# A change to a kernel

A Trainium2 kernel in Tile. Each change is traced through the code before it is run; then its result is given, and at the end why.

## The inputs

From the reference program:

~~~python
D_MODEL = 1024
BATCH = 1
SEQ = 512
DEPTH = 2
DEC_BATCH = 8
DEC_SEQ = 1
PAST_LEN = 4096
PAGE_SIZE = 128
N_META = 16
N_EVEN = (DEPTH + 1) // 2
N_ODD = DEPTH // 2
A_HEADS = 4
A_DK = 128
A_DV = 128
A_W = A_HEADS * A_DK
B_HEADS = 8
B_N = 64
B_W = B_HEADS * B_N
B_DECAY_LORA = 64
B_AAA_LORA = 64
B_GATE_LORA = 128
B_PROJ = 3 * B_W + B_DECAY_LORA + B_AAA_LORA + B_GATE_LORA
EVEN_PROJ = 4 * A_W + B_PROJ
EVEN_MIX = A_W + B_W
RWKV_GN_EPS = 64e-5
C_HEADS = 4
C_DK = 128
C_DV = 256
C_KW = C_HEADS * C_DK
C_VW = C_HEADS * C_DV
C_GATE_LORA = 16
C_GATE_TAU = 16.0
ODD_PROJ = 2 * C_KW + 2 * C_VW + C_GATE_LORA
D_FF = 2816
CHUNK = 32
RMS_EPS = 1e-6
kernel_name = 'hgrn2_rwkv7_gla_macaron_step'
~~~

The reference program's inputs, by name, type and shape:

~~~text
x_prompt: float32 [1, 512, 1024]
x_sample: float32 [8, 1, 1024]
state_hgrn: float32 [1, 8, 4, 128, 128]
state_rwkv: float32 [1, 8, 8, 64, 64]
state_rwkv_shift: float32 [1, 8, 1792]
state_gla: float32 [1, 8, 4, 128, 256]
meta_tokens: float32 [16, 1024]
norm_ffn1: float32 [2, 1024]
ffn1_gate: float32 [2, 1024, 2816]
ffn1_up: float32 [2, 1024, 2816]
ffn1_down: float32 [2, 2816, 1024]
norm_mix: float32 [2, 1024]
even_w_in: float32 [1, 1024, 3840]
hgrn_lb: float32 [1, 512]
hgrn_norm: float32 [1, 512]
rwkv_mu: float32 [1, 1792]
rwkv_w0: float32 [1, 512]
rwkv_w2: float32 [1, 64, 512]
rwkv_a0: float32 [1, 512]
rwkv_a2: float32 [1, 64, 512]
rwkv_g2: float32 [1, 128, 512]
rwkv_kk: float32 [1, 512]
rwkv_ka: float32 [1, 512]
rwkv_rk: float32 [1, 512]
rwkv_ln_w: float32 [1, 512]
rwkv_ln_b: float32 [1, 512]
even_w_out: float32 [1, 1024, 1024]
odd_w_in: float32 [1, 1024, 3088]
gla_gate_up: float32 [1, 16, 512]
gla_gate_b: float32 [1, 512]
gla_norm: float32 [1, 256]
odd_w_out: float32 [1, 1024, 1024]
norm_ffn2: float32 [2, 1024]
ffn2_gate: float32 [2, 1024, 2816]
ffn2_up: float32 [2, 1024, 2816]
ffn2_down: float32 [2, 2816, 1024]
final_norm: float32 [1024]
~~~

## The kernel

This version passes the check below. Parts that the changes do not touch are left out, as marked.

~~~python
import math
from contextlib import ExitStack, contextmanager
from itertools import chain
import numpy as np
import concourse.bass as bass
import concourse.tile as tile
from concourse import mybir
from concourse._compat import with_exitstack
F32 = mybir.dt.float32
F32R = mybir.dt.float32r
U8 = mybir.dt.uint8
AF = mybir.ActivationFunctionType
ALU = mybir.AluOpType
AX = mybir.AxisListType
T = 536
TP = 528
PARTS = [(0, 272), (272, 536)]
NM = 16
NB = 8
D = 1024
NK = 8
DFF = 2816
FT = 22
EPS = 1e-6
GN_EPS = 64e-5
DECAY_C = math.exp(-0.5)
CHUNKS = [(0, 16)] + [(16 + 64 * j, 64) for j in range(8)]
LEVELS = [1, 2, 4, 8, 16, 32, 64]
VECS = [
    ("norm_ffn1", 16), ("norm_mix", 16), ("norm_ffn2", 16), ("final_norm", 8),
    ("hgrn_lb", 4), ("hgrn_norm", 4), ("rwkv_mu", 14), ("rwkv_w0", 4), ("rwkv_a0", 4),
    ("rwkv_kk", 4), ("rwkv_ka", 4), ("rwkv_rk", 4), ("rwkv_ln_w", 4), ("rwkv_ln_b", 4),
    ("gla_gate_b", 4), ("gla_norm", 2),
]
VROW = {}
_r = 0
for _n, _c in VECS:
    VROW[_n] = _r
    _r += _c
NVEC = _r
NT = 6
NBD = 4
HRATE = 0.6
WPRIO = 0
CF_ID, CF_ONE, CF_BONE, CF_MG, CF_II, CF_RM, CF_END = 0, 128, 256, 384, 896, 1152, 1688
CU_R, CU_G, CU_END = 0, 6 * 256, 6 * 256 + 8 * 128
def const_arrays():
    p = np.arange(128)
    h, t = p // 64, p % 64
    same = h[:, None] == h[None, :]
    row, col = t[:, None], t[None, :]
    eye = np.eye(128, dtype=np.float32)
    cf = np.zeros((128, CF_END), np.float32)
    cf[:, CF_ID:CF_ID + 128] = eye
    cf[:, CF_ONE:CF_ONE + 128] = 1.0
    cf[:, CF_BONE:CF_BONE + 128] = same
    up_strict = same & (row < col)
    up_incl = row <= np.arange(64)[None, :]
    cf[:, CF_MG:CF_MG + 512] = np.concatenate(
        [same & (col < row), up_strict, up_incl, up_strict, up_incl], axis=1)
    cf[:, CF_II:CF_II + 256] = np.concatenate([eye, eye], axis=1)
    rm = np.ones((T,), np.float32)
    for c0, _ in CHUNKS:
        rm[c0] = 0.0
    rm[TP:] = 0.0
    cf[:, CF_RM:CF_RM + T] = rm[None, :]
    cu = np.zeros((128, CU_END), np.float32)
    for i, b in enumerate(LEVELS[:6]):
        low = same & (row // (2 * b) == col // (2 * b)) & ((row // b) % 2 == 1) & ((col // b) % 2 == 0)
        cu[:, CU_R + 256 * i:CU_R + 256 * i + 256] = np.concatenate([low, low.T], axis=1)
    s, u = p[:, None], p[None, :]
    cu[:, CU_G:CU_G + 128] = s == u
    for i, b in enumerate(LEVELS):
        m = (s // (2 * b) == u // (2 * b)) & ((u // b) % 2 == 1) & ((s // b) % 2 == 0)
        cu[:, CU_G + 128 * (i + 1):CU_G + 128 * (i + 2)] = m
    return cf, cu
@with_exitstack
def trunk(ctx, tc, A, O):
    nc = tc.nc
    P = 128
    cnt = [0]
    def til(pool, shape, tag, dt=F32, bufs=None):
        cnt[0] += 1
        kw = {} if bufs is None else {"bufs": bufs}
        return pool.tile(shape, dt, tag=tag, name=f"{tag}_{cnt[0]}", **kw)
    cst = ctx.enter_context(tc.tile_pool(name="cst", bufs=1))
    act = ctx.enter_context(tc.tile_pool(name="act", bufs=1))
    wpool = ctx.enter_context(tc.tile_pool(name="wpool", bufs=3))
    dram = ctx.enter_context(tc.tile_pool(name="dram", bufs=2, space=bass.MemoryType.DRAM))
    rings = {}
    @contextmanager
    def psum(**sizes):
        with ExitStack() as es:
            for tag, n in sizes.items():
                rings[tag] = es.enter_context(tc.tile_pool(name=f"ps{tag}", bufs=n, space=bass.MemoryType.PSUM))
            yield
    def bank(tag="m"):
        return til(rings[tag], [P, 512], tag)
    cf = til(cst, [P, CF_END], "cf")
    cu = til(cst, [P, CU_END], "cu", U8)
    ident = cf[:, CF_ID:CF_ID + P]
    ones = cf[:, CF_ONE:CF_ONE + P]
    bones = cf[:, CF_BONE:CF_BONE + P]
# ... lines 104 to 110 left out
    def vec(name, i):
        r = VROW[name] + i
        return vcol[:, r:r + 1]
    def wide(lhsT, rhs, fn, parts=PARTS, tag="m"):
        for a, b in parts:
            ps = bank(tag)
            nc.tensor.matmul(ps[:, :b - a], lhsT, rhs[:, a:b], start=True, stop=True)
            fn(ps[:, :b - a], slice(a, b))
    X = {}
    npool = ctx.enter_context(tc.tile_pool(name="npool", bufs=1))
    def sum_to_rstd(acc, scale, lhs, out):
        wide(lhs, acc, lambda ps, sl: nc.scalar.activation(out[:, sl], ps, AF.Sqrt, bias=epst[:, 0:1], scale=scale))
        nc.vector.reciprocal(out, out)
    def squares(tiles):
        acc = None
        for ap in tiles:
            if acc is None:
                acc = til(npool, [P, T], "acc")
                nc.scalar.activation(acc, ap, AF.Square)
            else:
                sq = til(npool, [P, T], "sq")
                nc.scalar.activation(sq, ap, AF.Square)
                nc.vector.tensor_add(acc, acc, sq)
        return acc
    def norm_split(name, l, sl=slice(0, T)):
        for k in range(NK):
            g = vec(name, 8 * l + k)
            x = X['x'][:, k, sl]
            nc.scalar.activation(hh[:, k, sl], x, AF.Copy, scale=g)
            nc.vector.scalar_tensor_tensor(hl[:, k, sl], x, g, hh[:, k, sl].bitcast(F32), ALU.mult, ALU.subtract)
    def norm_rstd():
        acc = squares([X['x'][:, k] for k in range(NK)])
        rstd = til(npool, [P, T], "rstd", bufs=2)
        sum_to_rstd(acc, 1.0 / D, ones, rstd)
        return rstd
    def norm_in(name, l):
        norm_split(name, l)
        return norm_rstd()
    def unit(w, r0, c0, nk):
        raw = til(wpool, [P, NK, P], "raw", bufs=2)
        hi = til(wpool, [P, NK, P], "whi", F32R, bufs=2)
        lo = til(wpool, [P, NK, P], "wlo", F32R, bufs=2)
        nc.sync.dma_start(raw[:, :nk], w[r0:r0 + nk * P, c0:c0 + P].rearrange("(k p) m -> p k m", p=P))
        with tc.high_priority(WPRIO):
            nc.scalar.copy(hi[:, :nk], raw[:, :nk])
            nc.vector.tensor_sub(lo[:, :nk], raw[:, :nk], hi[:, :nk].bitcast(F32))
        return hi, lo
    def dense(u, nk, rh, rl, fn, parts=PARTS):
        hi, lo = u
        for a, b in parts:
            ps = bank("d")
            o = ps[:, :b - a]
            for k in range(nk):
                h, l = rh(k)[:, a:b], rl(k)[:, a:b]
                nc.tensor.matmul(o, hi[:, k], h, start=(k == 0), stop=False)
                nc.tensor.matmul(o, hi[:, k], l, start=False, stop=False)
                nc.tensor.matmul(o, lo[:, k], h, start=False, stop=(k == nk - 1))
            fn(o, slice(a, b))
    def proj(w, c0, fn, parts=PARTS, u=None):
        dense(u or unit(w, 0, c0, NK), NK, lambda k: hh[:, k], lambda k: hl[:, k], fn, parts)
    def scaled(out, rstd):
        return lambda ps, sl: nc.vector.tensor_mul(out[:, sl], ps, rstd[:, sl])
    def ffn(l, pre, rstd, first=None, done=None):
        wg, wu, wd = A[f"{pre}_gate"][l], A[f"{pre}_up"][l], A[f"{pre}_down"][l]
        with tc.tile_pool(name="ffn", bufs=2) as fp:
            for k0, k1 in ((0, 8), (8, 16), (16, 22)):
# ... lines 177 to 191 left out
                for m in range(NK):
                    def add(ps, sl, xv=X['x'][:, m]):
                        nc.vector.scalar_tensor_tensor(xv[:, sl], ps, 0.5, xv[:, sl], ALU.mult, ALU.add)
                    dense(unit(wd, 128 * k0, 128 * m, nk), nk, lambda k: hid[k][0], lambda k: hid[k][1], add)
                    if done is not None and k1 == FT:
                        done(m)
    def mix_out(w, part):
        for m in range(NK):
            xv = X['x'][:, m]
            proj(w, 128 * m, lambda ps, sl: nc.vector.tensor_add(xv[:, sl], ps, xv[:, sl]), [part])
            yield
    def gla_core(hp, q, k, f, vs, emit_o, s_out, hb):
        nv = len(vs)
        W = 128 * nv
        acc = til(hp, [P, 4, P], "acc", bufs=hb)
# ... lines 207 to 261 left out
        S = [None]
# ... lines 263 to 267 left out
        for c in range(4):
            pkc = bank()
            nc.tensor.matmul(pkc[:, :W], ktm[:, c], vt[:, c], start=True, stop=True)
            s2 = til(hp, [P, W], "S", bufs=5 * hb)
            nc.vector.scalar_tensor_tensor(s2, S[-1], dch[:, c:c + 1], pkc[:, :W], ALU.mult, ALU.add)
            S.append(s2)
        nc.sync.dma_start(s_out, S[-1])
        yield
        for i in range(nv):
            vsl = slice(128 * i, 128 * i + 128)
# ... lines 278 to 282 left out
            for c in range(4):
                nc.tensor.matmul(ov[:, c], vt[:, c, vsl], acc[:, c], start=True, stop=False)
                nc.tensor.matmul(ov[:, c], S[c + 1][:, vsl], q[:, NM + P * c:NM + P * c + P], start=False, stop=True)
            emit_o(i, oc, slice(NM, TP))
            yield
    def gla_step(hp, q, k, f, vs, emit_o, st_in, st_out, hb, nb):
        nv = len(vs)
        W = 128 * nv
        vtm = til(hp, [NB, W], "vsm", bufs=hb)
        pv = bank()
        for i in range(nv):
            nc.tensor.transpose(pv[0:NB, 128 * i:128 * i + 128], vs[i][:, TP:T], ident)
        nc.scalar.copy(vtm, pv[0:NB, :W])
        dv = til(dram, [NB, W], f"dv{nv}")
        nc.sync.dma_start(dv, vtm)
        dvf = dv.rearrange("b w -> (b w)")
        po = bank()
        for b0 in range(0, NB, nb):
            full = [P, nb, W]
            bs = slice(TP + b0, TP + b0 + nb)
            vb = til(hp, full, "vb", bufs=hb)
            nc.sync.dma_start(vb.rearrange("p b w -> p (b w)"), dvf[b0 * W:(b0 + nb) * W].partition_broadcast(P))
            st = til(hp, full, "st", bufs=hb)
            nc.sync.dma_start(st, st_in[b0:b0 + nb].rearrange("b k v -> k b v"))
            nc.gpsimd.tensor_mul(vb, vb, k[:, bs].unsqueeze(2).to_broadcast(full))
            nc.vector.tensor_mul(st, st, f[:, bs].unsqueeze(2).to_broadcast(full))
            nc.vector.tensor_add(st, st, vb)
            nc.sync.dma_start(st_out[b0:b0 + nb].rearrange("b k v -> k b v"), st)
            for b in range(nb):
                for i in range(nv):
                    c = NB * i + b0 + b
                    nc.tensor.matmul(po[:, c:c + 1], st[:, b, 128 * i:128 * i + 128],
                                     q[:, TP + b0 + b:TP + b0 + b + 1], start=True, stop=True)
            yield
        for i in range(nv):
            emit_o(i, po[:, NB * i:NB * i + NB], slice(TP, T))
    def even_mixer(rstd, xd, left):
        w_in = A["even_w_in"][0]
        c0 = 2048
        right = ExitStack()
        mx = right.enter_context(tc.tile_pool(name="mx", bufs=1, side="right"))
        g2 = til(mx, [P, 512], "g2")
        lg = til(mx, [P, T], "lg")
        shl = til(mx, [P, 14, 9], "shl")
        R = [dict(sl=til(mx, [P, 4, T], f"sl{p}"), r=til(mx, [P, T], f"r{p}"), wc=til(mx, [P, 9], f"wc{p}"))
             for p in range(4)]
        oa = [til(mx, [P, T], f"oa{h}") for h in range(4)]
        nc.scalar.dma_start(g2, A["rwkv_g2"][0])
        with psum(d=4, m=4):
            with tc.tile_pool(name="etmp", bufs=1, side="right") as tmp:
                rwkv_in(tmp, rstd, w_in, c0, g2, lg, shl, R)
        with psum(d=2, m=2, w=4):
            pb = right.enter_context(tc.tile_pool(name="pb", bufs=1, side="right"))
            he = ExitStack()
            hp = he.enter_context(tc.tile_pool(name="hp", bufs=1))
            th = hgrn_thread(hp, rstd, w_in, oa)
            tw = waves(pb, R)
            state = {"h": True}
            late = None
            credit = 0.0
            def late_steps():
                hgrn_norm(oa)
                yield
                for p in range(4):
                    yield from rpost(pb, p, R[p], g2, lg, 0)
            xp = None
            for w in tw:
                if state["h"]:
                    credit += HRATE
                    while credit >= 1.0 and state["h"]:
                        credit -= 1.0
                        if next(th, None) is None:
                            state["h"] = False
                            he.close()
                            xp = left.enter_context(tc.tile_pool(name="xp1", bufs=1))
                            enter(xp, xd)
                elif w >= 6:
                    if late is None:
                        late = late_steps()
                    next(late, None)
            if state["h"]:
                for _ in th:
                    pass
                he.close()
                xp = left.enter_context(tc.tile_pool(name="xp1", bufs=1))
                enter(xp, xd)
            if late is None:
                late = late_steps()
            for _ in late:
                pass
            for p in (0, 2):
                gens = [rpost(pb, i, R[i], g2, lg, 1) for i in (p, p + 1)]
                while gens:
                    gens = [g for g in gens if next(g, 0) is None]
            for part in PARTS:
                for _ in mix_out(A["even_w_out"][0], part):
                    pass
                norm_split("norm_ffn2", 0, slice(*part))
        right.close()
    def hgrn_norm(oa):
        acc = squares(oa)
        ro = til(npool, [P, T], "rstd", bufs=2)
        sum_to_rstd(acc, 1.0 / 512, ones, ro)
        for k in range(4):
            nc.vector.tensor_mul(oa[k], oa[k], ro)
            gcol = vec("hgrn_norm", k)
            nc.scalar.activation(hh[:, k], oa[k], AF.Copy, scale=gcol)
            nc.vector.scalar_tensor_tensor(hl[:, k], oa[k], gcol, hh[:, k].bitcast(F32), ALU.mult, ALU.subtract)
    def hgrn_thread(hp, rstd, w_in, oa):
        lb = til(hp, [P, 4], "lb")
        oml = til(hp, [P, 4], "oml")
        l4 = vcol[:, VROW["hgrn_lb"]:VROW["hgrn_lb"] + 4]
        pe = til(hp, [P, 4], "pe")
        nc.vector.tensor_sub(pe, l4, l4)
        nc.scalar.activation(pe, pe, AF.Exp)
        rs = til(hp, [P, 4], "rs")
        nc.vector.reciprocal(rs, pe)
        nc.vector.tensor_mul(pe, pe, rs)
        nc.vector.tensor_sub(lb, pe, pe)
        nc.vector.tensor_scalar(oml, lb, -1.0, 1.0, ALU.mult, ALU.add)
        for h in range(4):
            q = til(hp, [P, T], "hq")
            proj(w_in, 128 * h, lambda ps, sl: nc.vector.scalar_tensor_tensor(
                q[:, sl], ps, 128.0 ** -0.5, rstd[:, sl], ALU.mult, ALU.mult))
            yield 1
            f = til(hp, [P, T], "hf")
            k = til(hp, [P, T], "hk")
            proj(w_in, 512 + 128 * h, scaled(f, rstd))
            nc.scalar.activation(k, f, AF.Sigmoid, scale=-1.0)
            nc.scalar.activation(f, f, AF.Sigmoid)
            nc.vector.tensor_scalar(f, f, oml[:, h:h + 1], lb[:, h:h + 1], ALU.mult, ALU.add)
            nc.scalar.activation(k, k, AF.Copy, scale=oml[:, h:h + 1])
            yield 1
            v = til(hp, [P, T], "hv")
            proj(w_in, 1024 + 128 * h, scaled(v, rstd))
            sv = til(hp, [P, T], "dlev", bufs=1)
            nc.scalar.activation(sv, v, AF.Sigmoid)
            nc.vector.tensor_mul(v, v, sv)
            yield 1
            ga = oa[h]
            proj(w_in, 1536 + 128 * h, scaled(ga, rstd))
            nc.scalar.activation(ga, ga, AF.Sigmoid)
            yield 1
            def emit_o(i, ps, sl):
                nc.vector.tensor_mul(oa[h][:, sl], ps, oa[h][:, sl])
            gens = [gla_step(hp, q, k, f, [v], emit_o, A["state_hgrn"][0, :, h], O["hgrn_sample"][0, :, h], 1, 4),
                    gla_core(hp, q, k, f, [v], emit_o, O["hgrn_prompt"][0, 0, h], 1)]
            while gens:
                gens = [g for g in gens if next(g, 0) is None]
                yield 1
    def rwkv_in(tmp, rstd, w_in, c0, g2, lg, shl, R):
        def tt():
            return til(tmp, [P, T], "t", bufs=NT)
        w2a2 = til(tmp, [P, 512], "w2a2")
        nc.scalar.dma_start(w2a2[0:64], A["rwkv_w2"][0])
        nc.scalar.dma_start(w2a2[64:128], A["rwkv_a2"][0])
        lw = til(tmp, [P, T], "lw")
        shp = til(tmp, [P, 14, NB], "shp")
        pst = bank()
        for m in range(14):
            if m % 4 == 0:
                shr = til(tmp, [NB, 512], "t", bufs=NT)
                w = min(512, 1792 - P * m)
                nc.scalar.dma_start(shr[:, :w], A["state_rwkv_shift"][0, :, P * m:P * m + w])
            nc.tensor.transpose(pst[:, NB * m:NB * m + NB], shr[:, P * (m % 4):P * (m % 4) + P], ident[0:NB, 0:NB])
        nc.scalar.copy(shp, pst[:, :14 * NB].rearrange("p (m b) -> p m b", b=NB))
        def shifted(m, out):
            pb = til(tmp, [P, T + 1], "pb", bufs=2)
            nc.gpsimd.memset(pb[:, 0:1], 0.0)
            proj(w_in, c0 + 128 * m, scaled(pb[:, 1:T + 1], rstd))
            nc.scalar.copy(shl[:, m], pb[:, TP:T + 1])
            df = tt()
            nc.gpsimd.tensor_sub(df[:, 0:TP], pb[:, 0:TP], pb[:, 1:TP + 1])
            nc.gpsimd.tensor_sub(df[:, TP:T], shp[:, m], pb[:, TP + 1:T + 1])
            nc.vector.scalar_tensor_tensor(out, df, vec("rwkv_mu", m), pb[:, 1:T + 1], ALU.mult, ALU.add)
        def prep(p):
            Q = R[p]
            r, bt, k, v, at, wc = Q["r"], Q["sl"][:, 0], Q["sl"][:, 1], Q["sl"][:, 2], Q["sl"][:, 3], Q["wc"]
            ws = til(tmp, [P, NB], "ws", bufs=2)
            shifted(p, r)
            shifted(4 + p, k)
            shifted(8 + p, v)
            ch = slice(128 * p, 128 * p + 128)
            sg = tt()
            wide(w2a2[0:64, ch], lw[0:64],
                 lambda ps, sl: nc.scalar.activation(sg[:, sl], ps, AF.Sigmoid, bias=vec("rwkv_w0", p)))
            a = tt()
            wide(w2a2[64:128, ch], lw[64:128],
                 lambda ps, sl: nc.scalar.activation(a[:, sl], ps, AF.Sigmoid, bias=vec("rwkv_a0", p)))
            sq = tt()
            nc.scalar.activation(sq, k, AF.Square, scale=vec("rwkv_kk", p))
            nm = tt()
            wide(bones, sq, lambda ps, sl: nc.scalar.activation(nm[:, sl], ps, AF.Sqrt))
            nc.vector.tensor_scalar_max(nm, nm, 1e-12)
            nc.vector.reciprocal(nm, nm)
            nc.vector.scalar_tensor_tensor(nm, k, vec("rwkv_kk", p), nm, ALU.mult, ALU.mult)
            cum = tt()
            nc.vector.tensor_tensor_scan(cum, rmask, sg, 0.0, ALU.mult, ALU.add)
            nc.vector.tensor_sub(sg, cum, sg)
            nc.scalar.activation(sg, sg, AF.Exp, scale=-DECAY_C)
            nc.vector.scalar_tensor_tensor(at, nm, -1.0, sg, ALU.mult, ALU.mult)
            w = sg
            nc.scalar.activation(w, cum, AF.Exp, scale=-DECAY_C)
            nc.scalar.activation(cum, cum, AF.Exp, scale=DECAY_C)
            nc.scalar.copy(ws, w[:, TP:T])
            nc.scalar.copy(wc[:, 0:1], w[:, 15:16])
            nc.scalar.copy(wc[:, 1:9], w[:, 16:TP].rearrange("p (c t) -> p c t", t=64)[:, :, 63])
            nc.gpsimd.memset(w[:, TP:T], 1.0)
            nc.gpsimd.memset(cum[:, TP:T], 1.0)
            nc.vector.tensor_mul(bt, nm, a)
            nc.vector.tensor_mul(bt, bt, cum)
            nc.vector.tensor_scalar(a, a, -1.0, vec("rwkv_ka", p), ALU.add, ALU.mult)
            nc.vector.scalar_tensor_tensor(k, a, 1.0, k, ALU.add, ALU.mult)
            nc.vector.tensor_mul(k, k, cum)
            nc.vector.tensor_mul(r, r, w)
            return ws
        def rsample(p, ws):
            Q = R[p]
            r, bt, k, v, at = Q["r"], Q["sl"][:, 0], Q["sl"][:, 1], Q["sl"][:, 2], Q["sl"][:, 3]
            sm = til(tmp, [NB, 5, P], "smp")
            p1, p2 = bank(), bank()
            srcs = [at[:, TP:T], ws, bt[:, TP:T], k[:, TP:T], r[:, TP:T]]
            for i, s in enumerate(srcs):
                dst = p1[0:NB, 128 * i:128 * i + 128] if i < 4 else p2[0:NB, 0:128]
                nc.tensor.transpose(dst, s, ident)
            nc.scalar.copy(sm[:, 0:4], p1[0:NB, :].rearrange("b (v c) -> b v c", v=4))
            nc.scalar.copy(sm[:, 4], p2[0:NB, 0:128])
            dr = til(dram, [2, 5, NB, 64], "dr")
            for h in range(2):
                nc.sync.dma_start(dr[h].rearrange("v b j -> b v j"), sm[:, :, 64 * h:64 * h + 64])
            def bc(i):
                t = til(tmp, [P, NB, 64], "u", bufs=3)
                for h in range(2):
                    src = dr[h, i].rearrange("b j -> (b j)").partition_broadcast(64)
                    nc.sync.dma_start(t[64 * h:64 * h + 64].rearrange("p b j -> p (b j)"), src)
                return t
            full = [P, NB, 64]
            st = til(tmp, full, "u", bufs=3)
            nc.sync.dma_start(st, A["state_rwkv"][0, :, 2 * p:2 * p + 2].rearrange("b h i j -> (h i) b j"))
            sa = til(tmp, [P, NB], "ssa", bufs=2)
            m = bc(0)
            nc.gpsimd.tensor_mul(m, st, m)
            nc.vector.tensor_reduce(sa, m, AX.X, ALU.add)
            w_ = bc(1)
            nc.gpsimd.tensor_mul(st, st, w_)
            b_ = bc(2)
            nc.gpsimd.tensor_mul(b_, b_, sa.unsqueeze(2).to_broadcast(full))
            nc.gpsimd.tensor_add(st, st, b_)
            k_ = bc(3)
            nc.gpsimd.tensor_mul(k_, k_, v[:, TP:T].unsqueeze(2).to_broadcast(full))
            nc.gpsimd.tensor_add(st, st, k_)
            nc.sync.dma_start(O["rwkv_sample"][0, :, 2 * p:2 * p + 2].rearrange("b h i j -> (h i) b j"), st)
            r_ = bc(4)
            nc.gpsimd.tensor_mul(r_, st, r_)
            nc.vector.tensor_reduce(at[:, TP:T], r_, AX.X, ALU.add)
        shifted(12, lw)
        shifted(13, lg)
        nc.scalar.activation(lw[0:64], lw[0:64], AF.Tanh)
        nc.scalar.activation(lg, lg, AF.Sigmoid)
        W = {}
        for p in range(4):
            W[p] = prep(p)
            if p > 0:
                rsample(p - 1, W[p - 1])
        rsample(3, W[3])
        for g in range(4):
            ms = range(4 * g, min(4 * g + 4, 14))
            psh = bank()
            for i, m in enumerate(ms):
                nc.tensor.transpose(psh[0:9, 128 * i:128 * i + 128], shl[:, m], ident)
            sho = til(tmp, [9, 512], "t", bufs=NT)
            w = 128 * len(ms)
            nc.scalar.copy(sho[:, :w], psh[0:9, :w])
            nc.sync.dma_start(O["shift_prompt"][0, :, 512 * g:512 * g + w], sho[0:1, :w])
            nc.sync.dma_start(O["shift_sample"][0, :, 512 * g:512 * g + w], sho[1:9, :w])
    def waves(pool, R):
        bd = []
        for i in range(NBD):
            b_ = til(pool, [P, 576], f"bd{i}")
            nc.gpsimd.memset(b_, 0.0)
            bd.append(b_)
        nu = [0]
        S = [None, None]
        sfin = []
        def stage_g(d, ci, U):
            t0, n = CHUNKS[ci]
            U["gm"] = til(pool, [P, 2, 512], "gm", bufs=3)
            U["tm"] = til(pool, [P, 2, 384], "tm", bufs=3)
            U["xx"] = til(pool, [P, 2, 256], "xx", bufs=3)
            U["bd"] = []
            for i in range(2):
                Q = R[2 * d + i]
                b_ = bd[nu[0] % NBD]
                nu[0] += 1
                U["bd"].append(b_)
                for h in range(2):
                    hs = slice(64 * h, 64 * h + 64)
                    dst = b_[hs, 0:512].rearrange("p (v c) -> p v c", v=4)[:, :, 64 * h:64 * h + n]
                    nc.vector.tensor_copy(dst, Q["sl"][hs, :, t0:t0 + n])
                nc.scalar.copy(b_[:, 512:512 + n], Q["r"][:, t0:t0 + n])
                g = bank("w")
                nc.tensor.matmul(g[:, 0:128], b_[:, 384:512], b_[:, 0:128], start=True, stop=True)
                nc.tensor.matmul(g[:, 128:320], b_[:, 0:128], b_[:, 384:576], start=True, stop=True)
                nc.tensor.matmul(g[:, 320:512], b_[:, 128:256], b_[:, 384:576], start=True, stop=True)
                nc.vector.tensor_mul(U["gm"][:, i], g, maskg)
                pt = bank("w")
                for v in range(3):
                    nc.tensor.transpose(pt[:, 128 * v:128 * v + 128], b_[:, 128 * v:128 * v + 128], ident)
                nc.scalar.copy(U["tm"][:, i], pt[:, :384])
            nc.scalar.copy(U["xx"], eye2.unsqueeze(1).to_broadcast([P, 2, 256]))
            nc.vector.copy_predicated(U["xx"], lmask(0), U["gm"][:, :, 0:256])
        def lmask(li):
            return cu[:, CU_R + 256 * li:CU_R + 256 * li + 256].unsqueeze(1).to_broadcast([P, 2, 256])
        def lev_t(U):
            pt = bank("w")
            U["t1"] = til(pool, [P, 2, P], "t1", bufs=2)
            for i in range(2):
                nc.tensor.matmul(pt[:, 128 * i:128 * i + 128], U["gm"][:, i, 128:256], U["xx"][:, i, 0:128],
                                 start=True, stop=True)
            nc.scalar.copy(U["t1"], pt[:, 0:256].rearrange("p (u c) -> p u c", u=2))
        def lev_d(U, li, last):
            pd = bank("w").rearrange("p (u c) -> p u c", u=2)
            xx, t1 = U["xx"], U["t1"]
            for i in range(2):
                if not last:
                    nc.tensor.matmul(pd[:, i, 0:128], xx[:, i, 128:256], t1[:, i], start=True, stop=True)
                nc.tensor.matmul(pd[:, i, 128:256], t1[:, i], xx[:, i, 128:256], start=True, stop=True)
            sl = slice(128, 256) if last else slice(0, 256)
            nc.vector.copy_predicated(xx[:, :, sl], lmask(li)[:, :, sl], pd[:, :, sl])
        def st_p(d, ci, U):
            pp = bank("w")
            first = S[d] is None
            for i in range(2):
                o = pp[:, 128 * i:128 * i + 128]
                nc.tensor.matmul(o, U["gm"][:, i, 320:448], U["tm"][:, i, 256:384], start=True, stop=first)
                if not first:
                    nc.tensor.matmul(o, U["bd"][i][:, 384:512], S[d][:, i], start=False, stop=True)
            U["pp"] = til(pool, [P, 2, P], "pp", bufs=2)
            nc.scalar.copy(U["pp"], pp[:, 0:256].rearrange("p (u c) -> p u c", u=2))
        def st_sa(d, ci, U):
            ps = bank("w")
            for i in range(2):
                nc.tensor.matmul(ps[:, 128 * i:128 * i + 128], U["xx"][:, i, 128:256], U["pp"][:, i],
                                 start=True, stop=True)
            U["sa"] = til(pool, [P, 2, P], "sa", bufs=2)
            nc.scalar.copy(U["sa"], ps[:, 0:256].rearrange("p (u c) -> p u c", u=2))
# ... lines 629 to 644 left out
        def st_y(d, ci, U):
# ... lines 646 to 648 left out
            for i in range(2):
                Q = R[2 * d + i]
# ... lines 651 to 654 left out
                nc.tensor.matmul(o, U["sa"][:, i], U["gm"][:, i, 256:256 + n], start=False, stop=True)
# ... lines 656 to 658 left out
        for w in range(10):
            A_, B_ = [], []
# ... lines 661 to 683 left out
        for d in range(2):
            for i in range(2):
# ... lines 686 to 691 left out
                nc.sync.dma_start(O["rwkv_prompt"][0, 0, 2 * p:2 * p + 2].rearrange("h i j -> (h i) j"), so)
    def rpost(pool, p, Q, g2, lg, part):
        a, b = PARTS[part]
        n = b - a
        r, k, v, y = (z[:, a:b] for z in (Q["r"], Q["sl"][:, 1], Q["sl"][:, 2], Q["sl"][:, 3]))
        def tt():
            return til(pool, [P, 272], "t", bufs=4)[:, :n]
        def over(lhsT, rhs, fn):
            wide(lhsT, rhs, lambda ps, sl: fn(ps), [(0, n)], "w")
# ... lines 701 to 703 left out
        sq = tt()
# ... lines 705 to 717 left out
    def odd_mixer(rstd, xd, left):
        w_in = A["odd_w_in"][0]
        with ExitStack() as es:
            mx = es.enter_context(tc.tile_pool(name="gx", bufs=1, side="right"))
            hp = es.enter_context(tc.tile_pool(name="gp", bufs=1, side="right"))
# ... lines 723 to 727 left out
            proj(w_in, 2048, scaled(gd, rstd))
            def gproj(h):
                q = til(mx, [P, T], "hq", bufs=4)
                proj(w_in, 128 * h, lambda ps, sl: nc.vector.scalar_tensor_tensor(
                    q[:, sl], ps, 128.0 ** -0.5, rstd[:, sl], ALU.mult, ALU.mult))
                yield 1
                f = til(mx, [P, T], "hf", bufs=4)
                e = til(mx, [P, T], "og", bufs=2)
                gb = vec("gla_gate_b", h)
                def gate(ps, sl):
                    nc.scalar.activation(e[:, sl], ps, AF.Abs, bias=gb)
                    nc.vector.tensor_scalar(f[:, sl], ps, gb, 0.0, ALU.add, ALU.min)
                wide(gup[:, 128 * h:128 * h + 128], gd[0:16], gate)
                nc.scalar.activation(e, e, AF.Exp, scale=-1.0)
                nc.scalar.activation(e, e, AF.Ln, bias=1.0)
                nc.vector.tensor_sub(f, f, e)
                nc.scalar.activation(f, f, AF.Exp, scale=1.0 / 16.0)
                k = til(mx, [P, T], "hk", bufs=4)
                proj(w_in, 512 + 128 * h, scaled(k, rstd))
                yield 1
                vs = []
                for i in range(2):
                    v = til(mx, [P, T], f"hv{i}", bufs=4)
                    proj(w_in, 1024 + 256 * h + 128 * i, scaled(v, rstd))
                    vs.append(v)
                    yield 1
                H[h] = q, k, f, vs
            def gcore(h):
                q, k, f, vs = H[h]
                def emit_o(i, ps, sl):
                    nc.scalar.copy(oall[:, 2 * h + i, sl], ps)
                return (gla_step(hp, q, k, f, vs, emit_o, A["state_gla"][0, :, h], O["gla_sample"][0, :, h], 2, 2),
                        gla_core(hp, q, k, f, vs, emit_o, O["gla_prompt"][0, 0, h], 2))
            sog = {}
            def gates(hs):
                for h in hs:
                    for i in range(2):
                        og = til(mx, [P, T], "og", bufs=2)
                        proj(w_in, 2064 + 256 * h + 128 * i, scaled(og, rstd))
                        s = til(mx, [P, T], "sog", bufs=8)
                        nc.scalar.activation(s, og, AF.Silu)
                        sog[2 * h + i] = s
                        yield 1
            def gpost(h, part):
                sl = slice(*part)
                n = part[1] - part[0]
                sq = [til(mx, [P, 272], "gsq", bufs=4)[:, :n] for _ in range(2)]
                for i in range(2):
                    nc.scalar.activation(sq[i], oall[:, 2 * h + i, sl], AF.Square)
                nc.vector.tensor_add(sq[0], sq[0], sq[1])
                ro = sq[1]
                wide(ones, sq[0], lambda ps, _: nc.scalar.activation(ro, ps, AF.Sqrt, bias=epst[:, 0:1],
                                                                    scale=1.0 / 256), [(0, n)])
                nc.vector.reciprocal(ro, ro)
                for i in range(2):
                    k = 2 * h + i
                    o = oall[:, k, sl]
                    nc.vector.tensor_mul(o, o, ro)
                    nc.vector.scalar_tensor_tensor(o, o, vec("gla_norm", i), sog[k][:, sl], ALU.mult, ALU.mult)
            def split(h, part):
                sl = slice(*part)
                for k in (2 * h, 2 * h + 1):
                    nc.scalar.copy(hh[:, k, sl], oall[:, k, sl])
                    nc.vector.tensor_sub(hl[:, k, sl], oall[:, k, sl], hh[:, k, sl].bitcast(F32))
            def drain(*gens):
                gens = list(gens)
                while gens:
                    gens = [g for g in gens if next(g, "end") != "end"]
            H = {}
            drain(gproj(0))
            drain(gproj(1))
            drain(*gcore(0), *gcore(1), chain(gproj(2), gproj(3)))
            drain(*gcore(2), *gcore(3), gates([0, 1]))
            for part in PARTS:
                gpost(0, part)
                gpost(1, part)
            drain(gates([2, 3]))
            for part in PARTS:
                gpost(2, part)
                gpost(3, part)
                for h in range(4):
                    split(h, part)
        xp = left.enter_context(tc.tile_pool(name="xp2", bufs=1))
        enter(xp, xd)
        with psum(d=4, m=4):
            for part in PARTS:
                for _ in mix_out(A["odd_w_out"][0], part):
                    pass
                norm_split("norm_ffn2", 1, slice(*part))
    def leave(left):
        xd = til(dram, [P, NK, T], "xd", bufs=2)
        nc.sync.dma_start(xd, X['x'])
        left.close()
        return xd
    def enter(xp, xd):
        X['x'] = til(xp, [P, NK, T], "xT")
        nc.sync.dma_start(X['x'], xd)
    def load(ld):
        nc.sync.dma_start(cf[:, 0:256], A["cf"][:, 0:256])
        xrows = []
        for j in range(5):
            n = 128 if j < 4 else 24
            xr = til(ld, [P, D], "xr", bufs=5)
            if j == 0:
                nc.sync.dma_start(xr[0:16], A["meta_tokens"])
                nc.sync.dma_start(xr[16:128], A["x_prompt"][0, 0:112])
            elif j < 4:
                nc.sync.dma_start(xr, A["x_prompt"][0, 128 * j - 16:128 * j + 112])
            else:
                nc.sync.dma_start(xr[0:16], A["x_prompt"][0, 496:512])
                nc.sync.dma_start(xr[16:24], A["x_sample"].rearrange("b o d -> (b o) d"))
            xrows.append((xr, n))
        first = unit(A["ffn1_gate"][0], 0, 0, NK)
        vrow = til(ld, [P, P], "vrow")
        for name, rows in VECS:
            r = VROW[name]
            src = A[name]
            if len(src.shape) == 1:
                v2 = src.rearrange("(r c) -> r c", c=P)
            else:
                v2 = src.rearrange("l (r c) -> (l r) c", c=P)
            nc.scalar.dma_start(vrow[r:r + rows], v2)
        nc.vector.memset(epst[:, 0:1], EPS)
        nc.vector.memset(epst[:, 1:2], GN_EPS)
        ss = til(ld, [P, 5], "ss")
        rstd = til(npool, [P, T], "rstd", bufs=2)
        for j, (xr, n) in enumerate(xrows):
            sq = til(ld, [P, D], "sqr", bufs=2)
            nc.scalar.activation(sq[0:n], xr[0:n], AF.Square, accum_out=ss[0:n, j:j + 1])
            for g in range(2):
                pt = bank()
                ptv = pt.rearrange("p (k c) -> p k c", k=4)
                for i in range(4):
                    k = 4 * g + i
                    nc.tensor.transpose(ptv[:, i, :n], xr[0:n, 128 * k:128 * k + 128], ident[0:n, 0:n])
                dst = X['x'][:, 4 * g:4 * g + 4, 128 * j:128 * j + n]
                nc.vector.tensor_copy(dst, ptv[:, :, :n])
        pv = bank()
        nc.tensor.transpose(pv[:, :NVEC], vrow[0:NVEC, :], ident[0:NVEC, 0:NVEC])
# ... lines 867 to 880 left out
    xp = left.enter_context(tc.tile_pool(name="xp0", bufs=1))
    X['x'] = til(xp, [P, NK, T], "xT")
    with psum(d=4, m=4):
        with tc.tile_pool(name="ld", bufs=1) as ld:
            first, rstd = load(ld)
        with tc.tile_pool(name="ld2", bufs=1) as ld:
# ... lines 887 to 890 left out
        rstd = norm_in("norm_mix", 0)
# ... lines 892 to 896 left out
        rstd = norm_in("norm_mix", 1)
        xd = leave(left)
    odd_mixer(rstd, xd, left)
    with psum(d=4, m=4):
        with tc.tile_pool(name="fin", bufs=1, side="right") as fin:
# ... lines 902 to 939 left out
_INS = ["x_prompt", "x_sample", "state_hgrn", "state_rwkv", "state_rwkv_shift", "state_gla", "meta_tokens",
# ... lines 941 to 944 left out
_OUTS = [("y_prompt", (1, 512, 1024)), ("y_sample", (8, 1, 1024)), ("hgrn_prompt", (1, 1, 4, 128, 128)),
# ... lines 946 to 948 left out
def kernel(**inputs):
# ... lines 950 to 957 left out
    for name in _INS + ["cf", "cu"]:
        a = cf if name == "cf" else cu if name == "cu" else _np.ascontiguousarray(inputs[name])
        arrays[f"in_{name}_dram"] = a
        ins[name] = nc.dram_tensor(f"in_{name}_dram", a.shape, _mybir.dt.from_np(a.dtype), kind="ExternalInput").ap()
    for i, (name, shape) in enumerate(_OUTS):
        outs[name] = nc.dram_tensor(f"out_{i}_dram", shape, _mybir.dt.float32, kind="ExternalOutput").ap()
# ... lines 964 to 968 left out
~~~

## The check

Each version is built for the chip and then run in the instruction-level simulator with its race detector on. The run must end, and the outputs must be finite and agree with the reference within bounds. A version can fail by a data race, a semaphore race, a deadlock, NaN or inf, wrong values, a read of memory that it has not written, or a refusal by the build. The simulator fills memory that was never written with NaN and refuses most reads of bytes that still belong to an earlier tile. Tile gives a tile its slot at its first write; tiles of one tag take their slots in the order in which the code first writes them, while other ready work may be reordered; a deadlock over slots is found when the kernel is built.

## Change 1, to the kernel above

~~~diff
--- before.py
+++ after.py
@@ -41,7 +41,10 @@
 NT = 6
 NBD = 4
 HRATE = 0.6
-WPRIO = 0
+OSTEP = 8
+ORATE = 0.75
+WPRIO = 60
+RS = 1
 CF_ID, CF_ONE, CF_BONE, CF_MG, CF_II, CF_RM, CF_END = 0, 128, 256, 384, 896, 1152, 1688
 CU_R, CU_G, CU_END = 0, 6 * 256, 6 * 256 + 8 * 128
 def const_arrays():
@@ -324,18 +327,20 @@
         g2 = til(mx, [P, 512], "g2")
         lg = til(mx, [P, T], "lg")
         shl = til(mx, [P, 14, 9], "shl")
-        R = [dict(sl=til(mx, [P, 4, T], f"sl{p}"), r=til(mx, [P, T], f"r{p}"), wc=til(mx, [P, 9], f"wc{p}"))
+        R = [dict(sl=til(mx, [P, 4, T], f"sl{p}"), r=til(mx, [P, T], f"r{p}"), wc=til(mx, [P, 9], f"wc{p}"),
+                  ws=til(mx, [P, NB], f"ws{p}"))
              for p in range(4)]
         oa = [til(mx, [P, T], f"oa{h}") for h in range(4)]
         nc.scalar.dma_start(g2, A["rwkv_g2"][0])
+        he = ExitStack()
+        hp = he.enter_context(tc.tile_pool(name="hp", bufs=1))
+        th = hgrn_thread(hp, rstd, w_in, oa)
         with psum(d=4, m=4):
             with tc.tile_pool(name="etmp", bufs=1, side="right") as tmp:
-                rwkv_in(tmp, rstd, w_in, c0, g2, lg, shl, R)
+                rwkv_in(tmp, rstd, w_in, c0, g2, lg, shl, R, th)
         with psum(d=2, m=2, w=4):
             pb = right.enter_context(tc.tile_pool(name="pb", bufs=1, side="right"))
-            he = ExitStack()
-            hp = he.enter_context(tc.tile_pool(name="hp", bufs=1))
-            th = hgrn_thread(hp, rstd, w_in, oa)
+            th = chain(rsample(R[3], 3, lambda i: til(npool, [P, T], ("acc", "sq")[i])), th) if RS else th
             tw = waves(pb, R)
             state = {"h": True}
             late = None
@@ -430,7 +435,7 @@
             while gens:
                 gens = [g for g in gens if next(g, 0) is None]
                 yield 1
-    def rwkv_in(tmp, rstd, w_in, c0, g2, lg, shl, R):
+    def rwkv_in(tmp, rstd, w_in, c0, g2, lg, shl, R, th):
         def tt():
             return til(tmp, [P, T], "t", bufs=NT)
         w2a2 = til(tmp, [P, 512], "w2a2")
@@ -455,13 +460,15 @@
             nc.gpsimd.tensor_sub(df[:, 0:TP], pb[:, 0:TP], pb[:, 1:TP + 1])
             nc.gpsimd.tensor_sub(df[:, TP:T], shp[:, m], pb[:, TP + 1:T + 1])
             nc.vector.scalar_tensor_tensor(out, df, vec("rwkv_mu", m), pb[:, 1:T + 1], ALU.mult, ALU.add)
+        def rows_in(p):
+            Q = R[p]
+            shifted(p, Q["r"])
+            shifted(4 + p, Q["sl"][:, 1])
+            shifted(8 + p, Q["sl"][:, 2])
         def prep(p):
             Q = R[p]
             r, bt, k, v, at, wc = Q["r"], Q["sl"][:, 0], Q["sl"][:, 1], Q["sl"][:, 2], Q["sl"][:, 3], Q["wc"]
-            ws = til(tmp, [P, NB], "ws", bufs=2)
-            shifted(p, r)
-            shifted(4 + p, k)
-            shifted(8 + p, v)
+            ws = Q["ws"]
             ch = slice(128 * p, 128 * p + 128)
             sg = tt()
             wide(w2a2[0:64, ch], lw[0:64],
@@ -495,56 +502,19 @@
             nc.vector.scalar_tensor_tensor(k, a, 1.0, k, ALU.add, ALU.mult)
             nc.vector.tensor_mul(k, k, cum)
             nc.vector.tensor_mul(r, r, w)
-            return ws
-        def rsample(p, ws):
-            Q = R[p]
-            r, bt, k, v, at = Q["r"], Q["sl"][:, 0], Q["sl"][:, 1], Q["sl"][:, 2], Q["sl"][:, 3]
-            sm = til(tmp, [NB, 5, P], "smp")
-            p1, p2 = bank(), bank()
-            srcs = [at[:, TP:T], ws, bt[:, TP:T], k[:, TP:T], r[:, TP:T]]
-            for i, s in enumerate(srcs):
-                dst = p1[0:NB, 128 * i:128 * i + 128] if i < 4 else p2[0:NB, 0:128]
-                nc.tensor.transpose(dst, s, ident)
-            nc.scalar.copy(sm[:, 0:4], p1[0:NB, :].rearrange("b (v c) -> b v c", v=4))
-            nc.scalar.copy(sm[:, 4], p2[0:NB, 0:128])
-            dr = til(dram, [2, 5, NB, 64], "dr")
-            for h in range(2):
-                nc.sync.dma_start(dr[h].rearrange("v b j -> b v j"), sm[:, :, 64 * h:64 * h + 64])
-            def bc(i):
-                t = til(tmp, [P, NB, 64], "u", bufs=3)
-                for h in range(2):
-                    src = dr[h, i].rearrange("b j -> (b j)").partition_broadcast(64)
-                    nc.sync.dma_start(t[64 * h:64 * h + 64].rearrange("p b j -> p (b j)"), src)
-                return t
-            full = [P, NB, 64]
-            st = til(tmp, full, "u", bufs=3)
-            nc.sync.dma_start(st, A["state_rwkv"][0, :, 2 * p:2 * p + 2].rearrange("b h i j -> (h i) b j"))
-            sa = til(tmp, [P, NB], "ssa", bufs=2)
-            m = bc(0)
-            nc.gpsimd.tensor_mul(m, st, m)
-            nc.vector.tensor_reduce(sa, m, AX.X, ALU.add)
-            w_ = bc(1)
-            nc.gpsimd.tensor_mul(st, st, w_)
-            b_ = bc(2)
-            nc.gpsimd.tensor_mul(b_, b_, sa.unsqueeze(2).to_broadcast(full))
-            nc.gpsimd.tensor_add(st, st, b_)
-            k_ = bc(3)
-            nc.gpsimd.tensor_mul(k_, k_, v[:, TP:T].unsqueeze(2).to_broadcast(full))
-            nc.gpsimd.tensor_add(st, st, k_)
-            nc.sync.dma_start(O["rwkv_sample"][0, :, 2 * p:2 * p + 2].rearrange("b h i j -> (h i) b j"), st)
-            r_ = bc(4)
-            nc.gpsimd.tensor_mul(r_, st, r_)
-            nc.vector.tensor_reduce(at[:, TP:T], r_, AX.X, ALU.add)
         shifted(12, lw)
         shifted(13, lg)
         nc.scalar.activation(lw[0:64], lw[0:64], AF.Tanh)
         nc.scalar.activation(lg, lg, AF.Sigmoid)
-        W = {}
-        for p in range(4):
-            W[p] = prep(p)
+        def sample(p):
+            for _ in rsample(R[p], p, lambda i: til(tmp, [P, T], f"u{i}", bufs=(1, 2)[i])):
+                pass
+        rows_in(0)
+        for p in range(3):
+            rows_in(p + 1)
+            prep(p)
             if p > 0:
-                rsample(p - 1, W[p - 1])
-        rsample(3, W[3])
+                sample(p - 1)
         for g in range(4):
             ms = range(4 * g, min(4 * g + 4, 14))
             psh = bank()
@@ -555,6 +525,59 @@
             nc.scalar.copy(sho[:, :w], psh[0:9, :w])
             nc.sync.dma_start(O["shift_prompt"][0, :, 512 * g:512 * g + w], sho[0:1, :w])
             nc.sync.dma_start(O["shift_sample"][0, :, 512 * g:512 * g + w], sho[1:9, :w])
+        next(th)
+        prep(3)
+        next(th)
+        sample(2)
+        next(th)
+        next(th)
+        if not RS:
+            sample(3)
+    def rsample(Q, p, buf):
+        r, bt, k, v, at = Q["r"], Q["sl"][:, 0], Q["sl"][:, 1], Q["sl"][:, 2], Q["sl"][:, 3]
+        full = [P, NB, 64]
+        srcs = [at[:, TP:T], Q["ws"], bt[:, TP:T], k[:, TP:T], r[:, TP:T]]
+        dr = til(dram, [2, 5, NB, 64], "dr")
+        for v0, v1 in ((0, 4), (4, 5)):
+            n = v1 - v0
+            ps = bank()
+            for i in range(n):
+                nc.tensor.transpose(ps[0:NB, 128 * i:128 * i + 128], srcs[v0 + i], ident)
+            sm = buf(0)[0:NB, :128 * n].rearrange("b (v c) -> b v c", v=n)
+            nc.scalar.copy(sm, ps[0:NB, :128 * n].rearrange("b (v c) -> b v c", v=n))
+            for h in range(2):
+                nc.sync.dma_start(dr[h, v0:v1].rearrange("v b j -> b v j"), sm[:, :, 64 * h:64 * h + 64])
+        yield
+        def vec3(i):
+            return buf(i)[:, :512].rearrange("p (b j) -> p b j", b=NB)
+        def bc(i):
+            t = vec3(1)
+            for h in range(2):
+                src = dr[h, i].rearrange("b j -> (b j)").partition_broadcast(64)
+                nc.sync.dma_start(t[64 * h:64 * h + 64].rearrange("p b j -> p (b j)"), src)
+            return t
+        st = vec3(0)
+        nc.sync.dma_start(st, A["state_rwkv"][0, :, 2 * p:2 * p + 2].rearrange("b h i j -> (h i) b j"))
+        m = bc(0)
+        nc.gpsimd.tensor_mul(m, st, m)
+        sa = Q["ws"]
+        nc.vector.tensor_reduce(sa, m, AX.X, ALU.add)
+        yield
+        w_ = bc(1)
+        nc.gpsimd.tensor_mul(st, st, w_)
+        yield
+        b_ = bc(2)
+        nc.gpsimd.tensor_mul(b_, b_, sa.unsqueeze(2).to_broadcast(full))
+        nc.gpsimd.tensor_add(st, st, b_)
+        yield
+        k_ = bc(3)
+        nc.gpsimd.tensor_mul(k_, k_, v[:, TP:T].unsqueeze(2).to_broadcast(full))
+        nc.gpsimd.tensor_add(st, st, k_)
+        yield
+        nc.sync.dma_start(O["rwkv_sample"][0, :, 2 * p:2 * p + 2].rearrange("b h i j -> (h i) b j"), st)
+        r_ = bc(4)
+        nc.gpsimd.tensor_mul(r_, st, r_)
+        nc.vector.tensor_reduce(at[:, TP:T], r_, AX.X, ALU.add)
     def waves(pool, R):
         bd = []
         for i in range(NBD):
@@ -795,18 +818,37 @@
                     gens = [g for g in gens if next(g, "end") != "end"]
             H = {}
             drain(gproj(0))
-            drain(gproj(1))
-            drain(*gcore(0), *gcore(1), chain(gproj(2), gproj(3)))
-            drain(*gcore(2), *gcore(3), gates([0, 1]))
-            for part in PARTS:
-                gpost(0, part)
-                gpost(1, part)
-            drain(gates([2, 3]))
-            for part in PARTS:
-                gpost(2, part)
-                gpost(3, part)
-                for h in range(4):
-                    split(h, part)
+            fill = chain(gproj(1), gates([0]), gproj(2), gates([1]), gproj(3), gates([2, 3]))
+            live = {}
+            credit = 0.0
+            done = 0
+            t = 0
+            while done < 4:
+                if t % OSTEP == 0 and t // OSTEP < 4:
+                    h = t // OSTEP
+                    while h not in H:
+                        next(fill)
+                    live[h] = list(gcore(h))
+                for h in list(live):
+                    live[h] = [g for g in live[h] if next(g, "end") != "end"]
+                    if not live[h]:
+                        del live[h]
+                        done += 1
+                        if done == 4:
+                            for _ in fill:
+                                pass
+                        while 2 * h + 1 not in sog:
+                            next(fill)
+                        for part in PARTS:
+                            gpost(h, part)
+                            if done == 4:
+                                for g in range(4):
+                                    split(g, part)
+                credit += ORATE
+                while credit >= 1.0:
+                    credit -= 1.0
+                    next(fill, None)
+                t += 1
         xp = left.enter_context(tc.tile_pool(name="xp2", bufs=1))
         enter(xp, xd)
         with psum(d=4, m=4):
~~~

### Trace

1. The hunks in order.
- Constants: `WPRIO` 0 to 60, new `OSTEP`, `ORATE`, `RS = 1`.
- `even_mixer`: `R[p]` gains `ws{p}` (`[P, NB]`, pool `mx`). Pool `hp` and `th` are now made before `etmp`, and `th` is handed to `rwkv_in`. In the second PSUM scope `th` becomes `chain(rsample(R[3], 3, ...), th)`, with buffers from `npool` tags `acc` and `sq`.
- `rwkv_in`: `rows_in` is split from `prep`, the nested `rsample` is removed, and the order of prep, sample and shift output changes, with four `next(th)` calls.
- New outer `rsample`: a generator with bare `yield`s, banks of tag `m`, DRAM tag `dr`.
- `odd_mixer`: a step loop with `fill`, `live`, `credit`, `done`.

2. `WPRIO`. It is only the argument of `tc.high_priority(WPRIO)` around the copy to `hi` and the subtraction to `lo`. Can raised priority make these read early? The copy still depends on the DMA into `raw`, and Tile tracks that dependency. The tags `whi` and `wlo` keep code order of first writes. No data ordering is removed.

3. `ws`. Who writes `Q["ws"]`? `prep` has `ws = Q["ws"]`, then `nc.scalar.copy(ws, w[:, TP:T])`. For p = 3, `prep(3)` runs in `rwkv_in` before the chained `rsample(R[3], ...)`. The transpose of `ws` reads it, and later `sa = Q["ws"]` is overwritten by `tensor_reduce`. Tile orders that as write after read. Closed.

4. Space. `hp` formerly lived beside `pb`; it now also lives beside `etmp`. Printed `etmp` tags: `t` 6 x 2144 = 12864, `w2a2` 2048, `lw` 2144, `shp` 448, `pb` 2 x 2148 = 4296, `u0` 2144, `u1` 4288, about 28 KB. Printed `pb` tags: `bd` 4 x 2304 = 9216, `gm` 3 x 4096 = 12288, `tm` 3 x 3072 = 9216, `xx` 3 x 2048 = 6144, plus `t1`, `pp`, `sa` and `t`, above 40 KB. So `hp` beside `etmp` asks less than `hp` beside `pb`. The growth in `mx` is only four `[P, 8]` tiles before padding. `hp` is on the default side and `etmp` on the right, so closing `etmp` first does not cross `hp`.

5. `rwkv_in` order. `rows_in(0)`; p = 0: `rows_in(1)`, `prep(0)`; p = 1: `rows_in(2)`, `prep(1)`, `sample(0)`; p = 2: `rows_in(3)`, `prep(2)`, `sample(1)`. All 14 `shifted` columns (12, 13 and 0 to 11) are done before the loop that transposes `shl[:, m]`. Then `next(th)`, `prep(3)`, `next(th)`, `sample(2)`, `next(th)`, `next(th)`. In `hgrn_thread` those four advances produce, for h = 0, `q`; `f` and `k`; `v`; and `ga = oa[0]` with its Sigmoid. Nothing for h = 1 to 3 has been traced. So `oa[0]` is written and `oa[1]`, `oa[2]`, `oa[3]` are not yet.

6. `rsample` buffers. In `etmp`, `u0` has one slot: `sm` for (0, 4), `sm` for (4, 5), then `st`. Each earlier tile has its last accessor (the `dr` DMAs) traced before the next first write. `u1` has two slots for `m`, `w_`, `b_`, `k_`, `r_`, each used and then dropped. For `npool`, `acc` and `sq` have one slot each; `st` holds `acc` while the `sq` tiles pass in turn. No cycle of slots here. `sample` drives the generator with `for _ in`, which ignores what is yielded. Banks: `d=2, m=2, w=4` makes 8, and `rsample` asks `bank()` of tag `m`, which exists. GpSimd operands are all SBUF.

7. The chained generator's driver. The unchanged loop in `even_mixer` says `if next(th, None) is None:`, followed by `state["h"] = False`, `he.close()` and the entry of `xp`. `hgrn_thread` always says `yield 1`, so None there means exhaustion. What does the new `rsample` yield? Its six statements are bare `yield`, each giving None, and `chain` passes the item through unchanged. Does the loop tell this None from the default? It does not.

8. Hand run. First w: credit 0.6, no step. Second w: credit 1.2, so one `next(th, None)`. `rsample` runs through the transposes, the two `sm` copies and the four `dr` DMAs, and reaches its first `yield`. The value is None, so the branch sets `state["h"] = False`, closes `he` and opens `xp1`. From then on `if state["h"]:` is false for every w. The body of `waves` is partly left out; the consumer tests `w >= 6` and the generator loops `for w in range(10)`, so it gives more than two items unless that test is dead. After the loop, `if state["h"]:` skips `for _ in th`. The chained `th` is therefore never advanced again.

9. Consequences. The rest of `rsample(R[3], ...)` is never traced: no `st`, no DMA into `O["rwkv_sample"]` for heads 6 and 7. `hgrn_thread` stays after its fourth `yield`: no `gla_step` or `gla_core` for head 0 and nothing at all for heads 1 to 3. The DMAs of `hgrn_sample` and `hgrn_prompt` are missing too. Yet `late_steps()` begins with `hgrn_norm(oa)`, which calls `squares(oa)`: `nc.scalar.activation(sq, ap, AF.Square)` with `ap = oa[1]`. No traced instruction writes `oa[1]`, `oa[2]` or `oa[3]` before that read. They belong to `mx`, with one tag each, and `sl`, `r` and the rest are under other tags. So ScalarE reads tiles that have no write before the read.

10. Form of that failure. Tile gives a tile a slot at its first write, and these have none before the read. Whether the builder objects at this point or the simulator meets NaN bytes, the fault is a read of memory never written. NaN in the outputs would be only its later sign. The Trainium skill does not say which message comes.

11. `odd_mixer`, briefly. `t = 0`: `h = 0` is in `H`; `gcore(0)` starts. `t = 8, 16, 24`: `while h not in H: next(fill)` pulls `gproj(1)`, `gproj(2)`, `gproj(3)` in the order of `fill`, which holds them all. `drain` and the new loop use `"end"` as their sentinel, so bare yields do no harm there. `while 2 * h + 1 not in sog` is served by `gates([0])`, `gates([1])`, `gates([2, 3])`. `split` overwrites `hh` only at `done == 4`, after `for _ in fill` has traced every projection that reads `hh`; the other heads' `gpost` are already traced by then. `sog` has 8 slots for 8 tiles. Nothing found here, apart from the unseen part of `gla_core`.

12. Weighing. The sentinel clash of step 7 happens while the program is traced, so it does not depend on any schedule; it cuts off the whole HGRN thread. The first met effect should be the Square of the unwritten `oa[1]`. Missing output DMAs (`hgrn_prompt`, `hgrn_sample`, part of `rwkv_sample`) would follow as NaN, but later. A build refusal over the unwritten tile is possible and is the same fault in another guise. The forecast is failure by a read of never-written memory.

Verdict before the run: it reads memory that it has not written, or goes out of bounds (chance of passing: 3 in 100).

### Result

The version read memory that it had not written, or went out of bounds.

~~~text
RuntimeError: Attempt to read data for sbuf tensor oa1_525_4380 (id: 375) accessed memory that's uninitialized
~~~

## Trying a fix

Steps 7 to 9 found this fault. The tensor `oa1_525_4380` is `oa[1]`, one of the tiles that step 9 leaves without a write before the read. The driver needs an end marker that a bare `yield` cannot produce; its test is the only printed one that confuses the two.

~~~diff
--- before.py
+++ after.py
@@ -357,5 +357,5 @@
                     while credit >= 1.0 and state["h"]:
                         credit -= 1.0
-                        if next(th, None) is None:
+                        if next(th, "end") == "end":
                             state["h"] = False
                             he.close()
~~~

With `"end"` as default, only exhaustion closes `he`, so `rsample(R[3], ...)` and all four HGRN heads are traced before `late_steps()` reads `oa`. The new load is the interleaving of `acc` and `sq` from `npool` with the waves; no other printed code takes these tags until the thread ends. The odd mixer was already built, yet its values and races may be hidden behind this error, and parts of `gla_core` are unseen. A pass is likely. Chance of passing: 87 in 100.

The patched version passed the check.

The run confirms that `"end"` keeps the thread alive to its exhaustion; the patched version was not run on a chip. The patch cures the fault and gives up no overlap and no part of the change. Giving each `yield` in `rsample` a non-None value would serve as well. "no other printed code takes these tags" holds of `npool` alone: `gla_core` takes an `acc` from `hp`. The constants and the odd mixer's loop were not tested alone.

## Why change 1 failed

A driver that reads a default of `next` as exhaustion is right only while no item equals that default. The rule comes from the code's own sentinel. Before the change the driver advanced `hgrn_thread` alone, which says `yield 1` throughout, and `rsample` was a plain function that yielded nothing.

The fault is not only the check's: the program lacks the HGRN work of heads 1 to 3, head 0's `gla_step`/`gla_core` and the rest of `rsample(R[3], ...)`, with their output DMAs, so outputs on a chip would be wrong (not run).

The trace in hindsight. The forecast was right. Step 7 decided it, by asking what the new generator yields to a driver that tests for None; steps 8 and 9 carried it to the unwritten tile.

Step 7 is false in one count: "Its six statements are bare `yield`". There are five, after the `dr` DMAs, the `tensor_reduce`, the `w_` multiply, the `b_` add and the `k_` add. The conclusion is unaffected. Step 11 is false where it says that `while h not in H: next(fill)` pulls the three `gproj` at `t = 8, 16, 24`. By then the credit of 0.75 per step has advanced `fill` at least 6, 12 and 18 times, and `H[1]`, `H[2]` and `H[3]` are set at its 5th, 11th and 17th advance, so that loop finds each head in `H` and pulls nothing. Each head's inputs are still there when its `gcore` starts.

The result settles step 10's doubt: the simulator reported uninitialized memory, not the builder. Step 8 rested on the partly left-out `waves` for the number of trips; step 4's comparison rested on partly printed pools, and step 11 left `gla_core` unseen. The message bears out step 8, since the thread could be cut only if the second trip came; the patched version's pass is consistent with step 4 and with step 11's conclusion, in the simulator only.

To carry over. When a generator is chained in front of another, check every item that it can yield, None for a bare `yield`, against the sentinel of every loop that tests for one; here None meant finished.
